# A change to a kernel

A Trainium2 kernel in raw Bass. Each change is traced through the code before it is run; then its result is given, and at the end why.

## The inputs

From the reference program:

~~~python
D_MODEL = 1024
BATCH = 1
SEQ = 256
DEPTH = 2
GRID_W = 64
CTX_LEN = 256
HEAD_DIM = 64
ROPE_THETA = 10000.0
NORM_EPS = 1e-6
Q_BLOCK = 128
NEG_INF = -1e30
ADA_CHUNKS = 6
NA_HEADS = 8
NA_WIN_H = 8
NA_WIN_W = 16
DIFF_HEADS = 4
DIFF_V_DIM = 2 * HEAD_DIM
GQA_Q_HEADS = 8
GQA_KV_HEADS = 2
GQA_GROUP = GQA_Q_HEADS // GQA_KV_HEADS
MLA_HEADS = 8
MLA_NOPE = 64
MLA_ROPE = 32
MLA_QK = MLA_NOPE + MLA_ROPE
MLA_V = 64
MLA_Q_RANK = 256
MLA_KV_RANK = 128
D_FF = 2816
N_EXPERTS = 8
TOP_K = 2
D_FF_EXPERT = 3584
MOE_BLOCK = 128
N_EVEN = (DEPTH + 1) // 2
N_ODD = DEPTH // 2
EVEN_COLS = (NA_HEADS * HEAD_DIM, NA_HEADS * HEAD_DIM, NA_HEADS * HEAD_DIM,
             DIFF_HEADS * 2 * HEAD_DIM, DIFF_HEADS * 2 * HEAD_DIM, DIFF_HEADS * DIFF_V_DIM)
ODD_COLS = (GQA_Q_HEADS * HEAD_DIM, GQA_KV_HEADS * HEAD_DIM, GQA_KV_HEADS * HEAD_DIM,
            MLA_Q_RANK, MLA_KV_RANK, MLA_ROPE)
EVEN_IN = sum(EVEN_COLS)
ODD_IN = sum(ODD_COLS)
~~~

The reference program's inputs, by name, type and shape:

~~~text
x: float32 [1, 256, 1024]
c: float32 [1, 1024]
ctx: float32 [1, 256, 1024]
c_ctx: float32 [1024]
ada_w: float32 [2, 1024, 6144]
ada_b: float32 [2, 6144]
norm1_g: float32 [2, 1024]
norm2_g: float32 [2, 1024]
ev_w_in: float32 [1, 1024, 3072]
ev_w_out: float32 [1, 1024, 1024]
na_q_g: float32 [1, 64]
na_k_g: float32 [1, 64]
na_rpb: float32 [1, 8, 15, 31]
diff_q_g: float32 [1, 64]
diff_k_g: float32 [1, 64]
diff_lq1: float32 [1, 64]
diff_lk1: float32 [1, 64]
diff_lq2: float32 [1, 64]
diff_lk2: float32 [1, 64]
diff_subln_g: float32 [1, 128]
ffn_w_gate: float32 [1, 1024, 2816]
ffn_w_up: float32 [1, 1024, 2816]
ffn_w_down: float32 [1, 2816, 1024]
od_w_in: float32 [1, 1024, 1184]
od_w_out: float32 [1, 1024, 1024]
gqa_q_g: float32 [1, 64]
gqa_k_g: float32 [1, 64]
mla_cq_g: float32 [1, 256]
mla_w_uq: float32 [1, 256, 768]
mla_ckv_g: float32 [1, 128]
mla_w_ukv: float32 [1, 128, 1024]
mla_q_g: float32 [1, 96]
mla_k_g: float32 [1, 96]
moe_router: float32 [1, 1024, 8]
moe_w1: float32 [1, 8, 1024, 3584]
moe_w3: float32 [1, 8, 1024, 3584]
moe_w2: float32 [1, 8, 3584, 1024]
~~~

## The kernel

This version passes the check below. Parts that the changes do not touch are left out, as marked.

~~~python
import math
from contextlib import ExitStack
import numpy as np
import concourse.bass as bass
from concourse import mybir
F32 = mybir.dt.float32
F32R = mybir.dt.float32r
I32 = mybir.dt.int32
ALU = mybir.AluOpType
ACT = mybir.ActivationFunctionType
AX = mybir.AxisListType
P = 128
D = 1024
KT = D // P
S_LAT = 256
S_ALL = 512
GRID_W = 64
HD = 64
NA_WIN_W = 16
# ... lines 20 to 25 left out
D_FFE = 3584
FTE = D_FFE // P
NE = 8
# ... lines 29 to 31 left out
CAP = 128
ROUNDS = -(-S_LAT // CAP)
LAM_INIT = 0.8 - 0.6 * math.exp(-0.3 * 0)
# ... lines 35 to 43 stand in the diff
UF = 2
FU = 1024
QF = 4
# ... lines 47 to 54 left out
VEC_N = _o
# ... lines 56 to 63 left out
def rope_table(dim, tile):
    pos = np.arange(tile * P, tile * P + P)
    half = dim // 4
# ... lines 67 to 74 left out
def shape_constants():
# ... lines 76 to 85 left out
    col = np.arange(GRID_W)
# ... lines 87 to 92 left out
    def __init__(self, eng, sem, reg=None, per=0):
        self.eng, self.sem, self.reg, self.per, self.n = eng, sem, reg, per, 0
    def after(self, ins):
        ins.then_inc(self.sem, 1)
        self.n += 1
        self.eng.wait_ge(self.sem, self.n if self.reg is None else self.reg * self.per + self.n)
def build_kernel(nc, a, out):
    with ExitStack() as ctx:
        def sb(name, shape, dt=F32):
            return ctx.enter_context(nc.sbuf_tensor(name, shape, dt))
        def sem(name):
            return ctx.enter_context(nc.semaphore(name))
        xT = sb("xT", [P, KT, S_ALL])
        cst = sb("cst", [P, CST_N])
        vec = sb("vec", [P, VEC_N])
# ... lines 108 to 112 left out
        ada = sb("ada", [P, 2, 48, 2])
# ... lines 114 to 124 left out
        nit = sb("nit", [P, 1], I32)
        ring012 = sb("ring", [P, RING - 1, SLOT])
# ... lines 127 to 145 left out
        whi = sb("whi", [P, URING, UNIT], F32R)
        wlo = sb("wlo", [P, URING, UNIT], F32R)
        hidr = sb("hidr", [P, 2, FTE, CAP], F32R)
        xgr = sb("xgr", [P, 2, KT, CAP], F32R)
        ytok = sb("ytok", [P, D])
        xtok = sb("xtok", [P, D])
# ... lines 152 to 158 stand in the diff
        def cv(name, lo=0, hi=None):
            o, w = CST_AT[name]
            return cst[:, o + lo:o + (w if hi is None else hi)]
# ... lines 162 to 164 left out
        ident = cv("ident")
# ... lines 166 to 189 left out
        O1 = area(12288, 2, 1024)
        btf = etab[:, :]
        htok = btf[:, 0:2 * D].rearrange("p (a b) -> p a b", b=D)
        NI = ROUNDS * NE + 1
        def tail(o, *dims):
            n = int(np.prod(dims))
            v = btf[:, 2 * D + o:2 * D + o + n]
            if len(dims) == 2:
                return v.rearrange("p (a b) -> p a b", b=dims[1])
            return v.rearrange("p (a b c) -> p a b c", b=dims[1], c=dims[2])
# ... lines 200 to 206 stand in the diff
        tn = [scr[:, 6 + i, :] for i in range(3)]
        acc = scr[:, 2:6, :]
# ... lines 209 to 250 left out
        mslot_full = [sem(f"expert_slot_full{i}") for i in range(MRING)]
        s_scond = sem("silu_cond_ready")
        d_step = sem("dve_step")
# ... lines 254 to 259 left out
        for nm in ("n00", "n01", "n10", "n11"):
# ... lines 261 to 263 left out
        for nm in ("L0", "L1", "UQ"):
# ... lines 265 to 267 left out
        for nm in ("A0", "A1"):
# ... lines 269 to 271 left out
        outp = {}
        for nm in ("O0", "O1"):
            outp[nm] = {k: sem(f"out{nm}_{k}") for k in ("done", "added")}
# ... lines 275 to 289 left out
        items_rd = sem("item_count_ready")
        z_set = sem("zeros_set")
        s_zero = sem("item_rows_cleared")
        idx_rd = sem("item_rows_ready")
# ... lines 294 to 305 stand in the diff
        m_xl = sem("expert_tokens_low_ready")
        m_hi = sem("unit_high_ready")
        m_lo = sem("unit_low_ready")
        m_pe = sem("unit_used")
        m_silu = sem("expert_silu_ready")
        m_mul = sem("expert_hidden_ready")
        m_t = sem("expert_hidden_turned")
        m_hh = sem("expert_hidden_high_ready")
        m_hl = sem("expert_hidden_low_ready")
        m_ya = sem("expert_sum_copied_by_act")
        m_yb = sem("expert_sum_copied_by_dve")
# ... lines 317 to 323 left out
        for nm, js in (("F0", range(0, 6)), ("D0", range(0, 4)), ("F0", range(6, 11)), ("D0", range(4, 8))):
# ... lines 325 to 356 left out
        for nm in ("O0", "O1"):
# ... lines 358 to 365 left out
        def v3(ap, b):
            return ap.rearrange("p (a b) -> p a b", b=b)
        units = {"L0": [], "L1": [], "UQ": []}
        nv = 0
        for j in range(6):
            for t in range(4):
                u = len(units["L0"])
                g = at["W0", j]
                un = dict(g=g, t=t, lhs=[hT[:, k, t * P:(t + 1) * P] for k in range(KT)],
                          w=[slot3(g, 512)[:, k, :] for k in range(KT)], width=512, bank=u % 4,
                          last=(t == 3), copies=[], groups=[])
# ... lines 377 to 392 left out
        for c, t in [(0, 0), (0, 1)] + [(1, t) for t in range(4)] + [(2, t) for t in range(4)]:
# ... lines 394 to 399 left out
            un = dict(g=g, t=t, lhs=[hT[:, k, t * P:(t + 1) * P] for k in range(KT)],
                      w=[wv[:, k, 0:width] for k in range(KT)], width=width, bank=b,
                      last=(t == (1 if c == 0 else 3)), copies=[], groups=[], sq=ps[b][:, 0:min(width, 512)])
# ... lines 403 to 481 left out
        def att_plan(layer):
            diffs, heads = [], []
            tiles = range(4) if layer == 0 else range(2)
            for t in tiles:
# ... lines 486 to 488 left out
                for p in range(4):
                    qs = slice(t * P, (t + 1) * P)
                    lo, hi = slice(0, 64), slice(64, 128)
# ... lines 492 to 536 left out
        ROOT_STEP = 20
        def job_at(pl, i):
# ... lines 539 to 546 stand in the diff
            def load(g, dst, src, wait=True):
                if g >= RING and wait:
                    sp.wait_ge(*released[g - RING])
                sp.dma_start(dst, src).then_inc(slot_full[slot_of(g)], 16)
            def cols(w, c0, n):
                return w[:, c0:c0 + n].rearrange("(k p) n -> p k n", p=P)
            sp.dma_start(cond[:, :], a["cond"]).then_inc(s_cond, 16)
            sp.dma_start(xT[:, :, 0:S_LAT], a["xT"].rearrange("(k p) n -> p k n", p=P)).then_inc(s_x, 16)
            sp.dma_start(xT[:, :, S_LAT:S_ALL], a["ctxT"].rearrange("(k p) n -> p k n", p=P)).then_inc(s_x, 16)
            square = {"A0a": (a["ada_w"][0], 0), "A0b": (a["ada_w"][0], 2048), "A1": (a["ada_w"][1], 0),
                      "W0": (a["ev_w_in"], 0), "O0": (a["ev_w_out"], 0), "W1": (a["od_w_in"], 0),
                      "O1": (a["od_w_out"], 0)}
            xs_rows = xs.rearrange("(n p) d -> p n d", p=P)
            for g, (nm, j) in enumerate(order):
                if nm == "F0" and 2 <= j <= 4:
                    n0, n1 = ((0, 6), (6, 12), (12, NI))[j - 2]
# ... lines 563 to 570 stand in the diff
                    w, c0 = square[nm]
                    load(g, slot3(g, 512), cols(w, c0 + 512 * j, 512))
# ... lines 573 to 585 left out
            def expert_chunk(e, c):
                m = mslot[c % MRING]
                if c < 14:
                    return m.rearrange("p (a b) -> p a b", b=QF * P), w13[c % 2][e, c // 2]
                return m.rearrange("p (a b) -> p a b", b=D), w2[e, c - 14]
            def expert_load(e, c, sem_, value):
# ... lines 592 to 626 stand in the diff
        def _(pool):
            ch = Chain(pool, p_step)
# ... lines 629 to 631 left out
            for rr in range(2):
                for h in range(8):
                    off = (h * RPB_DR + 1 - rr) * RPB_ROW + GRID_W - 1
                    pool.dma_start(bt[rr * 64:rr * 64 + 64, h, :, :],
                                   bass.AP(rp.tensor, off, [[2 * GRID_W - 2, 64], [RPB_ROW, 6], [1, 64]])).then_inc(s_bt, 16)
            pool.wait_ge(gain_rd, 1)
            def rotate(nm):
                s = proj[nm]
                for un in units[nm]:
# ... lines 641 to 673 left out
                    pool.sem_inc(s["rotated"], 1)
            def att_pool(nm):
                s, pl = att[nm], plans[nm]
                for jb in pl["jobs"]:
# ... lines 678 to 681 left out
                    for e in range(2):
                        c = (2 * i + e) % 64
                        pr = prob[2 * (i % 3) + e][:, 0:jb["nk"]]
                        pool.tensor_scalar(pr, pr, rsum[:, c:c + 1], 1.0, ALU.mult, ALU.mult).then_inc(s["scaled"], 1)
# ... lines 686 to 688 left out
            pool.memset(zeros, 0.0).then_inc(z_set, 1)
            for f in range(FT):
                pool.wait_ge(f_hh, f + 1)
                if f == 10:
                    pool.wait_ge(s_zero, 64)
# ... lines 694 to 699 left out
            pool.wait_ge(s_zero, 64)
            pool.wait_ge(idx_rd, 1)
            for t in range(2):
# ... lines 703 to 714 stand in the diff
            act.dma_start(adab[:, :, :].rearrange("p a b -> p (a b)"), a["adab"]).then_inc(s_cst, 16)
            act.dma_start(ng[:, :, :, :].rearrange("p a b c -> p (a b c)"), a["ng"]).then_inc(s_cst, 16)
            act.dma_start(cst[:, :], a["cst"]).then_inc(s_cst, 16)
            act.dma_start(vec[:, :], a["vec"].partition_broadcast(P)).then_inc(s_cst, 16)
            act.dma_start(rtr[:, :, :], a["moe_router"].rearrange("(k p) n -> p k n", p=P)).then_inc(s_cst, 16)
            act.wait_ge(s_cond, 16)
            act.activation(scond[:, :], cond[:, :], ACT.Silu).then_inc(s_scond, 1)
# ... lines 722 to 736 left out
            def proj_act(nm):
                s = proj[nm]
                def squares(un):
# ... lines 740 to 742 left out
                    else:
                        act.wait_ge(s["done"], un["x"] + 1)
# ... lines 745 to 757 left out
                def store(un):
                    v = un["v"]
                    act.wait_ge(s["turned"], v + 1)
                    bank = ps[4 + v % 2]
# ... lines 762 to 775 left out
            def att_act(nm):
                s, pl = att[nm], plans[nm]
                tiles = 0
                for i in range(NSTEP[nm]):
# ... lines 780 to 795 left out
                    if jb is not None and jb["last"]:
                        g, t = jb["group"], jb["t"]
                        bank = ps[6 + g % 2]
# ... lines 799 to 822 left out
            for k in range(KT):
                if k >= 4:
                    act.wait_ge(norm["n00"]["summed"], k - 3)
                act.activation(sq[k % 4], xT[:, k, :], ACT.Square).then_inc(norm["n00"]["square"], 1)
            act.wait_ge(eps_set, 1)
            root("n00", S_ALL, KT)
            for j in range(4):
# ... lines 830 to 832 left out
                act.activation(adar[0:2, j % 2, :], ps[j % 2][0:2, :], ACT.Copy).then_inc(ada_row, 1)
# ... lines 834 to 839 left out
            def unit_high(u):
# ... lines 841 to 845 left out
                act.activation(unit_parts(u)[0], w, ACT.Copy).then_inc(f_hi, 1)
# ... lines 847 to 855 left out
            for u in range(UF, NUF + UF + 1):
                if u - UF - 1 in up_at:
                    f = up_at[u - UF - 1]
                    act.wait_ge(mul_rd, 2 + f + 1)
                    act.activation(hidh[:, kept(f), :], hbuf[f % 2], ACT.Copy).then_inc(f_hh, 1)
                if u < NUF:
                    unit_high(u)
                if u - UF in gate_at:
# ... lines 864 to 867 left out
                    act.activation(sq[f % 2], ps[2 * (f % 2)][:, :], ACT.Silu).then_inc(silu_rd, 1)
            root("n10", S_ALL)
            shift("n10", 1, 0, S_ALL)
# ... lines 871 to 876 stand in the diff
                for hh in range(2):
                    act.wait_ge(tok_t, 2 * t + hh + 1)
                    act.activation(htok[:, t, hh * 512:(hh + 1) * 512], ps[2 * t + hh][:, :], ACT.Copy).then_inc(tok_rd, 1)
# ... lines 880 to 921 stand in the diff
            dve.memset(eps[:, :], EPS).then_inc(eps_set, 1)
            dve.wait_ge(s_cst, 80)
            for n in ("na_q_g", "diff_q_g", "gqa_q_g"):
                dve.tensor_scalar(vv(n), vv(n), HD ** -0.5, None, ALU.mult)
            dve.tensor_scalar(vv("mla_q_g"), vv("mla_q_g"), float(MLA_QK) ** -0.5, None, ALU.mult)
            dve.tensor_scalar(vv("diff_subln_g"), vv("diff_subln_g"), 1.0 - LAM_INIT, None, ALU.mult).then_inc(gain_rd, 1)
# ... lines 928 to 930 left out
            dve.tensor_reduce(lamt[:, 0:2], v3(dots[:, 0:128], 64), AX.X, ALU.add).then_inc(lam_in, 1)
# ... lines 932 to 941 left out
            def acc_step(g, par, nq, k, q, base):
# ... lines 943 to 946 left out
                col = scond[:, 2 * k + q:2 * k + q + 1]
                if k == 0:
                    ins = dve.tensor_scalar(d, w, col, None, ALU.mult)
                else:
                    dve.wait_ge(acc_st, base + nq * (k - 1) + q + 1)
# ... lines 952 to 956 left out
            def acc_take(n, m, nq):
                dve.wait_ge(sum_rd, n + 1)
                ms = slice(m, m + 4)
                dve.tensor_tensor(adam[:, ms, 0:nq], ps[6 + n % 2][:, 0:8].rearrange("p (m c) -> p m c", c=2)[:, :, 0:nq],
                                  adabm[:, ms].unsqueeze(2).to_broadcast([P, 4, nq]), ALU.add).then_inc(take_rd, 1)
# ... lines 962 to 977 left out
            def proj_dve(nm, between=lambda x: None):
# ... lines 979 to 989 left out
                def reduce(un):
                    if un["groups"]:
# ... lines 992 to 994 left out
                        for gr in un["groups"]:
                            lo, hi = gr["sq"]
# ... lines 997 to 1035 left out
            def att_dve(nm):
                s, pl = att[nm], plans[nm]
                for i in range(NSTEP[nm] + 1):
                    jb = job_at(pl, i)
                    if is_pair(jb):
                        n = jb["pair"]
                        for e in range(2):
                            c = (2 * n + e) % 64
                            bank = ps[2 * (n % 2) + e]
# ... lines 1045 to 1051 left out
                    if is_pair(jb):
# ... lines 1053 to 1058 left out
                        else:
# ... lines 1060 to 1064 left out
                            dve.scalar_tensor_tensor(out=p1, in0=p1, scalar=rsum[:, c + 1:c + 2], in1=p0,
                                                     op0=ALU.mult, op1=ALU.add).then_inc(s["mixed"], 1)
                    elif jb is not None:
# ... lines 1068 to 1071 left out
                        dve.tensor_tensor(o3, o3, vv("diff_subln_g").unsqueeze(1).to_broadcast([P, 4, P]),
                                          ALU.mult).then_inc(s["mixed"], 1)
                    jb = job_at(pl, i - LAG_PV - 1)
                    if jb is not None and jb["last"] and jb["kind"] == "diff":
# ... lines 1076 to 1078 left out
                        dve.tensor_reduce(ssf[:, 4 * t:4 * t + 4], v3(osq, P), AX.X, ALU.add).then_inc(s["ored"], 1)
                    if nm == "A0" and i == ROOT_STEP:
# ... lines 1081 to 1087 stand in the diff
                    dve.wait_ge(s["done"], d + 1)
                    for c in range(nc_):
                        tc = slice(c * S_LAT, (c + 1) * S_LAT)
                        ins = dve.scalar_tensor_tensor(out=xT[:, d, tc], in0=ps[d % 4][:, tc],
                                                       scalar=ada[:, l, 16 + d, c:c + 1], in1=xT[:, d, tc],
                                                       op0=ALU.mult, op1=ALU.add)
                    ins.then_inc(s["added"], 1)
                    dve.wait_ge(s["added"], d + 1)
                    x = xT[:, d, 0:nt]
# ... lines 1097 to 1102 stand in the diff
                        ins.then_inc(norm[after]["square"], 1)
                    else:
                        ch.after(ins)
            norm_recip("n00", S_ALL)
            dve.wait_ge(ada_tr, 4)
            dve.tensor_tensor(adam[:, 0:16, :], ps[7][:, 0:32].rearrange("p (m c) -> p m c", c=2),
                              adabm[:, 0:16].unsqueeze(2).to_broadcast([P, 16, 2]), ALU.add).then_inc(ada_rd, 1)
# ... lines 1110 to 1114 left out
            def between(x):
                n = len(units["L0"])
                for c, k, q in steps[len(steps) * x // n:len(steps) * (x + 1) // n]:
                    if k == 0 and q == 0 and c >= 2:
                        acc_take(c - 2, 16 + 4 * (c - 2), 2)
                    acc_step(at["A0b", c], c % 2, 2, k, q, c * 2 * (KT - 1))
                if x == 10:
                    bias_dve()
# ... lines 1123 to 1128 left out
            def unit_low(u):
                hi, lo = unit_parts(u)
                dve.wait_ge(f_hi, u + 1)
                dve.tensor_tensor(lo, unit_src[u][1], hi.bitcast(F32), ALU.subtract).then_inc(f_lo, 1)
            chunk_at = {first_unit("F0", c): c for c in range(FT // 2)}
            chunk_at[first_unit("D0", 4)] = FT // 2
            def modulate(v):
# ... lines 1136 to 1145 left out
                base = (KT - 1) * (8 * 2 + 2 * min(c, 4) + max(c - 4, 0))
# ... lines 1147 to 1171 left out
            for u in range(UF, NUF + UF + 1):
                if u - UF - 1 in up_at:
# ... lines 1174 to 1178 left out
                    dve.tensor_tensor(hbuf[f % 2], sq[f % 2], ps[2 * (f % 2) + 1][:, :], ALU.mult).then_inc(mul_rd, 1)
# ... lines 1180 to 1204 left out
            dve.wait_ge(take_rd, 20)
            mod(1, 1, 1)
# ... lines 1207 to 1216 stand in the diff
            rank = cv("rank").unsqueeze(1).to_broadcast([P, 2, NE])
            dve.wait_ge(rt_mm, 1)
            ch.after(dve.tensor_copy(R(0), ps[5][:, 0:2 * NE].rearrange("p (t e) -> p t e", e=NE)))
# ... lines 1220 to 1228 left out
            dve.tensor_tensor(R(5), R(2), R(4), ALU.add).then_inc(rt_sel, 1)
            dve.tensor_tensor(ro[:, 7, 0, 0:2], col[1], col[0], ALU.subtract).then_inc(rt_ein, 1)
# ... lines 1231 to 1239 left out
                ins = dve.tensor_scalar(sel[:, t, :], cv("iota"), first[:, t:t + 1], R(5)[:, t, 0:1],
                                        ALU.is_equal, ALU.mult)
# ... lines 1242 to 1246 left out
            ch.after(dve.tensor_tensor(R(15), R(13), R(4), ALU.mult))
            dve.tensor_reduce(ro[:, 22, 0, 0:2], R(14), AX.X, ALU.add)
            ch.after(dve.tensor_reduce(ro[:, 22, 1, 0:2], R(15), AX.X, ALU.add))
            dve.tensor_scalar(slot_i[:, :, :], ro[:, 22, :, 0:2], float(NE * CAP), None, ALU.add).then_inc(idx_rd, 1)
# ... lines 1251 to 1303 stand in the diff
                pe.wait_ge(slot_full[slot_of(g)], 16 * loads_upto(g))
            def norm_pe(nm, nt, total):
                s = norm[nm]
                pe.wait_ge(s["square"], 1)
                pe.matmul(ps[6][:, 0:nt], ones[:, :], total[:, 0:nt], start=True, stop=True).then_inc(s["summed"], 1)
# ... lines 1309 to 1329 left out
            def ada_sum(n, par, nq, i=None):
                pe.wait_ge(acc_rd, n + 1 if i is None else i * 2 + (n + 1))
# ... lines 1332 to 1364 left out
            def att_pe(nm):
                s, pl = att[nm], plans[nm]
                for i in range(NSTEP[nm]):
# ... lines 1368 to 1376 left out
                    if is_pair(jb):
                        n, g = jb["pair"], jb["group"]
                        bank = ps[6 + g % 2]
# ... lines 1380 to 1435 left out
            def between(x):
                for c in range(8):
                    if x == min(3 * c + 4, len(units["L0"])):
                        ada_sum(c, c % 2, 2)
# ... lines 1440 to 1504 left out
            pe.wait_ge(norm["n11"]["ready"], KT)
# ... lines 1506 to 1520 left out
            pe.matmul(ps[4][:, 0:NE], up, ch0, start=True, stop=True)
            pe.matmul(ps[4][:, NE:2 * NE], ones[:, :], ch0, start=True, stop=False)
            pe.matmul(ps[4][:, NE:2 * NE], up, ch1, start=False, stop=True)
            pe.matmul(ps[4][:, 2 * NE:3 * NE], ones[:, :], ch0, start=True, stop=False)
# ... lines 1525 to 1532 stand in the diff
                    for q in range(4):
                        d = 4 * hh + q
                        for t in range(2):
                            ins = pe.matmul(ps[4 + hh][:, q * CAP:(q + 1) * CAP], htok[:, t, d * P:(d + 1) * P],
                                            sel[:, t, :], start=(t == 0), stop=(t == 1))
                    ins.then_inc(m_gat, 1)
            def turn_tokens(n):
                pe.wait_ge(x_full, n * 16 + 16)
                for hh in range(2):
                    for q in range(4):
# ... lines 1543 to 1563 stand in the diff
                            ins = pe.matmul(bank[:, :], xgr[:, 1, kk, :], hi[:, ws], start=False, stop=(kk == KT - 1))
# ... lines 1565 to 1604 stand in the diff
    x = {k: np.asarray(v) for k, v in inputs.items()}
    def tiles(v):
# ... lines 1607 to 1609 left out
    lo = GRID_W - NA_WIN_W
# ... lines 1611 to 1634 left out
~~~

## The check

Each version is built for the chip and then run in the instruction-level simulator with its race detector on. The run must end, and the outputs must be finite and agree with the reference within bounds. A version can fail by a data race, a semaphore race, a deadlock, NaN or inf, wrong values, a read of memory that it has not written, or a refusal by the build. The simulator fills memory that was never written with NaN and refuses most reads of bytes that still belong to an earlier tile.

## Change 1, to the kernel above

~~~diff
--- before.py
+++ after.py
@@ -35,9 +35,10 @@
 RING = 4
 SLOT = 4096
 MRING = 3
-UNIT = SLOT // 2
-NU = 42
-URING = 3
+UNIT = SLOT // 4
+NU = 84
+URING = 7
+LO0 = 12
 MCH = 21
 HALF_T = (12, 10)
 NUF = 4 * (FT // 2) + 4 * 8
@@ -152,7 +153,11 @@
         hidtok = sb("hidtok", [P, 2, QF * P])
         sg = sb("sg", [P, 2, QF * P])
         sel = sb("sel", [P, 2, CAP])
+        gsel = sb("gsel", [P, 2, CAP])
+        pgT = sb("pgT", [P, S_LAT])
         slot_i = sb("slot_i", [P, 2, 2], I32)
+        slot_b = sb("slot_b", [P, 2, 2], I32)
+        picked = sb("picked", [P, D])
         xs = nc.dram_tensor("expert_tokens", ((ROUNDS * NE + 1) * CAP, D), F32, kind="Internal").ap()
         ys = nc.dram_tensor("expert_outputs", (ROUNDS * NE * CAP, D), F32, kind="Internal").ap()
         ps = [ctx.enter_context(nc.psum_tensor(f"ps{b}", [P, 512], F32)) for b in range(8)]
@@ -200,7 +205,7 @@
         ro = tail(0, 24, 2, NE)
         kn = tail(384, 3, P)
         zeros = work[:, 15360:16384]
-        pick = [[ring012[:, 0, (2 * c + t) * D:(2 * c + t + 1) * D] for t in range(2)] for c in range(2)]
+        pick = [[htok[:, 0, :], picked[:, :]], [htok[:, 1, :], vec[:, 0:D]]]
         mslot = [ring012[:, i, :] for i in (1, 2, 0)]
         sq = [scr[:, i, :] for i in range(4)]
         rt, rstd = scr[:, 4, :], scr[:, 5, :]
@@ -294,12 +299,18 @@
         xs_rd = sem("token_rows_stored")
         x_full = sem("expert_tokens_loaded")
         y_st = sem("expert_output_stored")
-        y_last = sem("last_expert_output_stored")
+        y_all = sem("outputs_before_last_item_stored")
+        bidx_rd = sem("rows_before_last_item_ready")
         pick_rd = [sem(f"choices_loaded{t}") for t in range(2)]
-        c_first = sem("first_choice_scaled")
+        c_scaled = sem("choices_scaled")
         c_both = sem("choices_summed")
         c_turn = sem("choices_turned")
-        c_add = sem("choices_added")
+        m_gsel = sem("last_item_gates_ready")
+        m_pgt = sem("last_item_gates_turned")
+        m_pg = sem("last_item_gates_copied")
+        y_half = sem("last_item_first_half_done")
+        m_sc = sem("last_item_scattered")
+        m_add = sem("last_item_added")
         m_sel = sem("expert_select_ready")
         m_gat = sem("expert_gathered")
         m_xh = sem("expert_tokens_high_ready")
@@ -539,8 +550,8 @@
             return pl["jobs"][i] if 0 <= i < len(pl["jobs"]) else None
         def is_pair(jb):
             return jb is not None and jb["kind"] != "sub"
-        def gate_of(c, t):
-            return ro[:, 19 + c, 0, t:t + 1]
+        def R(i):
+            return ro[:, i, :, :]
         block = ctx.enter_context(nc.Block())
         @block.sync
         def _(sp):
@@ -563,8 +574,8 @@
                     sp.wait_ge(z_set, 1)
                     sp.dma_start(xs_rows[:, n0:n1, :], zeros.unsqueeze(1).to_broadcast([P, n1 - n0, D])).then_inc(s_zero, 16)
                 if (nm, j) == ("F0", 5):
-                    sp.dma_start(ys[NE * CAP:, :].rearrange("(n p) d -> p n d", p=P),
-                                 zeros.unsqueeze(1).to_broadcast([P, NE, D])).then_inc(s_zero, 16)
+                    sp.dma_start(ys[(NE - 1) * CAP:, :].rearrange("(n p) d -> p n d", p=P),
+                                 zeros.unsqueeze(1).to_broadcast([P, NE + 1, D])).then_inc(s_zero, 16)
                 if (nm, j) == ("W1", 2):
                     load(g, rslot(g)[:, 0:KT * 160].rearrange("p (a b) -> p a b", b=160), cols(a["od_w_in"], 1024, 160))
                 elif nm in square:
@@ -592,35 +603,36 @@
                 sp.wait_ge(sem_, value)
                 dst, src = expert_chunk(e, c)
                 sp.dma_start(dst, src).then_inc(mslot_full[c % MRING], 16)
-            sp.sem_inc(y_st, 32)
+            sp.sem_inc(y_st, 16)
+            sp.sem_inc(m_lo, LO0)
             for c in range(MCH):
                 if c < MRING:
                     expert_load(0, c, *released[PRE - 1 - (3, 2, 0)[c]])
                 else:
-                    expert_load(0, c, m_lo, 2 * (c - MRING) + 2)
+                    expert_load(0, c, m_lo, LO0 + 4 * (c - MRING) + 4)
                 if c == 12:
                     sp.wait_ge(xs_rd, 64)
                     sp.wait_ge(m_gat, 2)
                     sp.dma_start(xtok[:, :], xs[CAP:2 * CAP, :]).then_inc(x_full, 16)
             sp.wait_ge(items_rd, 1)
-            total = sp.value_load(nit[0:1, 0:1], min_val=NE, max_val=NE * ROUNDS)
-            with sp.Fori(1, total) as n:
-                e = n % NE
+            last_n = sp.value_load(nit[0:1, 0:1], min_val=NE - 1, max_val=NE * ROUNDS - 1)
+            def item_load(n, last):
+                e = NE - 1 if last else n % NE
                 for c in range(MCH):
-                    expert_load(e, c, m_lo, n * NU + 2 * (c - MRING) + 2)
+                    expert_load(e, c, m_lo, n * NU + (LO0 + 4 * (c - MRING) + 4))
                     if c == 5:
-                        sp.wait_ge(m_ya, n + 1)
-                        sp.wait_ge(m_yb, n + 1)
+                        sp.wait_ge(m_ya, n * 1)
+                        sp.wait_ge(m_yb, n * 1)
                         sp.dma_start(ys[bass.ds((n - 1) * CAP, CAP), :], ytok[:, :]).then_inc(y_st, 16)
-                    if c == 12:
+                    if c == 12 and not last:
                         sp.wait_ge(m_gat, n * 2 + 2)
                         sp.dma_start(xtok[:, :], xs[bass.ds((n + 1) * CAP, CAP), :]).then_inc(x_full, 16)
-            sp.wait_ge(m_ya, total + 1)
-            sp.wait_ge(m_yb, total + 1)
-            sp.dma_start(ys[bass.ds((total - 1) * CAP, CAP), :], ytok[:, :]).then_inc(y_last, 16)
+            with sp.Fori(1, last_n) as n:
+                item_load(n, False)
+            item_load(last_n, True)
             outk = out.rearrange("(k p) n -> p k n", p=P)
             for i in range(4):
-                sp.wait_ge(c_add, i + 1)
+                sp.wait_ge(m_add, 4 + i + 1)
                 sp.dma_start(outk[:, 2 * i:2 * i + 2, :], xT[:, 2 * i:2 * i + 2, 0:S_LAT]).then_inc(s_out, 16)
             sp.wait_ge(s_out, 64)
         @block.gpsimd
@@ -703,12 +715,21 @@
                 for c in range(2):
                     pool.indirect_dma_start(xs, bass.IndirectOffsetOnAxis(ap=slot_i[:, c, t:t + 1], axis=0),
                                             htok[:, t, :], None).then_inc(xs_rd, 16)
-            pool.wait_ge(y_last, 16)
+            pool.wait_ge(items_rd, 1)
+            last_n = pool.value_load(nit[0:1, 0:1], min_val=NE - 1, max_val=NE * ROUNDS - 1)
+            pool.wait_ge(y_st, last_n * 16 + 16)
+            pool.sem_inc(y_all, 1)
+            pool.wait_ge(y_all, 1)
+            pool.wait_ge(xs_rd, 64)
+            pool.wait_ge(bidx_rd, 1)
             for t in range(2):
                 for c in range(2):
                     pool.indirect_dma_start(pick[c][t], None, ys,
-                                            bass.IndirectOffsetOnAxis(ap=slot_i[:, c, t:t + 1], axis=0))\
+                                            bass.IndirectOffsetOnAxis(ap=slot_b[:, c, t:t + 1], axis=0))\
                         .then_inc(pick_rd[t], 16)
+            for t in range(2):
+                pool.wait_ge(c_scaled, 2 * t + 2)
+                pool.tensor_tensor(pick[1][t], pick[1][t], pick[0][t], ALU.add).then_inc(c_both, 1)
         @block.scalar
         def _(act):
             ch = Chain(act, a_step)
@@ -871,6 +892,16 @@
             proj_act("L1")
             proj_act("UQ")
             att_act("A1")
+            def unit_hi(u, base):
+                if u % 4 == 0:
+                    c = u // 4
+                    full = 112 * (u // NU) + 16 * ((c % MCH) // MRING + 1)
+                    act.wait_ge(mslot_full[c % MRING], full if base is None else base * 112 + full)
+                act.activation(whi[:, u % URING, :], mslot[(u // 4) % MRING][:, (u % 4) * UNIT:(u % 4 + 1) * UNIT],
+                               ACT.Copy).then_inc(m_hi, 1)
+            act.wait_ge(outp["O1"]["done"], 4)
+            for u in range(URING):
+                unit_hi(u, None)
             root("n11", S_LAT)
             shift("n11", 1, 1, S_LAT)
             for t in range(2):
@@ -880,42 +911,41 @@
             act.wait_ge(rt_ein, 1)
             act.activation(ro[:, 8, 0, 0:2], ro[:, 7, 0, 0:2], ACT.Exp).then_inc(rt_ex, 1)
             act.wait_ge(items_rd, 1)
-            total = act.value_load(nit[0:1, 0:1], min_val=NE, max_val=NE * ROUNDS)
+            last_n = act.value_load(nit[0:1, 0:1], min_val=NE - 1, max_val=NE * ROUNDS - 1)
             def tokens_high(n):
                 for hh in range(2):
                     act.wait_ge(m_gat, hh + 1 if n is None else n * 2 + (hh + 1))
                     act.activation(xgr[:, 0, 4 * hh:4 * hh + 4, :], v3(ps[4 + hh][:, :], CAP), ACT.Copy)\
                        .then_inc(m_xh, 1)
-            def sum_copy(n):
-                act.wait_ge(m_pe, n * NU + URING)
+            def item_act(n, last):
+                for h in range(NU):
+                    j = (h - 4) // 8
+                    if h % 8 == 4 and 0 <= j < 7:
+                        act.wait_ge(m_pe, n * NU + (8 * j + 4))
+                        act.activation(sg[:, j % 2, :], ps[4 + 2 * (j % 2)][:, :], ACT.Silu).then_inc(m_silu, 1)
+                    j = (h - 13) // 8
+                    if h % 8 == 5 and 0 <= j < 7:
+                        act.wait_ge(m_t, n * 7 + (j + 1))
+                        act.activation(hidr[:, 0, QF * j:QF * j + QF, :], v3(ps[2 + j % 2][:, :], CAP), ACT.Copy)\
+                           .then_inc(m_hh, 1)
+                    if h == 66 and not last:
+                        tokens_high(n + 1)
+                    if last and h in (44, 46, 48, 50):
+                        t, c = (h - 44) // 4, (h - 44) // 2 % 2
+                        act.wait_ge(bidx_rd, 1)
+                        act.wait_ge(pick_rd[t], 32)
+                        act.activation(pick[c][t], pick[c][t], ACT.Copy, scale=R(1)[:, c, t:t + 1]).then_inc(c_scaled, 1)
+                    if h + URING < NU or not last:
+                        act.wait_ge(m_pe, n * NU + (h + 1))
+                        unit_hi(h + URING, n)
+                if last:
+                    act.wait_ge(y_half, 1)
                 act.wait_ge(y_st, n * 16 + 16)
                 act.activation(ytok[:, 0:512], ps[0][:, :], ACT.Copy).then_inc(m_ya, 1)
             tokens_high(None)
-            with act.Fori(0, total) as n:
-                for h in range(NU):
-                    if h == 3:
-                        sum_copy(n)
-                    j = (h - 6) // 4
-                    if h % 4 == 2 and 0 <= j < 7:
-                        act.wait_ge(m_pe, n * NU + (4 * j + 4 + URING))
-                        act.activation(sg[:, j % 2, :], ps[4 + 2 * (j % 2)][:, :], ACT.Silu).then_inc(m_silu, 1)
-                    j = (h - 10) // 4
-                    if h % 4 == 2 and 0 <= j < 7:
-                        act.wait_ge(m_t, n * 7 + (j + 1))
-                        act.activation(hidr[:, 0, QF * j:QF * j + QF, :], v3(ps[2 + j % 2][:, :], CAP), ACT.Copy)\
-                           .then_inc(m_hh, 1)
-                    if h == 37:
-                        tokens_high(n + 1)
-                    if h % 2 == 0:
-                        c = h // 2
-                        act.wait_ge(mslot_full[c % MRING], n * 112 + 16 * (c // MRING + 1))
-                    act.wait_ge(m_pe, n * NU + (h + 1))
-                    act.activation(whi[:, h % URING, :], mslot[(h // 2) % MRING][:, (h % 2) * UNIT:(h % 2 + 1) * UNIT],
-                                   ACT.Copy).then_inc(m_hi, 1)
-            sum_copy(total)
-            for t in range(2):
-                act.wait_ge(pick_rd[t], 32)
-                act.activation(pick[0][t], pick[0][t], ACT.Copy, scale=gate_of(0, t)).then_inc(c_first, 1)
+            with act.Fori(0, last_n) as n:
+                item_act(n, False)
+            item_act(last_n, True)
         @block.vector
         def _(dve):
             ch = Chain(dve, d_step)
@@ -1081,7 +1111,7 @@
                         dve.wait_ge(s["oroot"], 1)
                         ch.after(dve.reciprocal(rs8[:, 0:2, :], rt8[:, 0:2, :]))
                 dve.wait_ge(s["pv"], len(pl["pairs"]))
-            def out_dve(nm, l, nc_, after):
+            def out_dve(nm, l, nc_, after, between=lambda d: None):
                 s = outp[nm]
                 nt = nc_ * S_LAT
                 for d in range(KT):
@@ -1097,6 +1127,8 @@
                     if d == 0:
                         ch.after(dve.tensor_tensor(sq[0][:, 0:nt], x, x, ALU.mult))
                         continue
+                    if d >= 4:
+                        between(d - 1)
                     ch.after(dve.tensor_tensor(sq[1][:, 0:nt], x, x, ALU.mult))
                     ins = dve.tensor_tensor(sq[0][:, 0:nt], sq[0][:, 0:nt], sq[1][:, 0:nt], ALU.add)
                     if d == KT - 1:
@@ -1207,10 +1239,15 @@
             proj_dve("L1")
             proj_dve("UQ")
             att_dve("A1")
-            out_dve("O1", 1, 1, "n11")
+            def unit_lo(u, base):
+                dve.wait_ge(m_hi, u + 1 if base is None else base * NU + (u + 1))
+                dve.tensor_tensor(wlo[:, u % URING, :], mslot[(u // 4) % MRING][:, (u % 4) * UNIT:(u % 4 + 1) * UNIT],
+                                  whi[:, u % URING, :].bitcast(F32), ALU.subtract).then_inc(m_lo, 1)
+            def first_units(d):
+                for u in ((0, 1), (2, 3), (4, 5), (6,))[d - 3]:
+                    unit_lo(u, None)
+            out_dve("O1", 1, 1, "n11", first_units)
             norm_dve("n11", 1, 1, S_LAT)
-            def R(i):
-                return ro[:, i, :, :]
             def B(ap):
                 return ap.unsqueeze(2).to_broadcast([P, 2, NE])
             col = [ro[:, 16 + i, 0, 0:2] for i in range(8)]
@@ -1251,53 +1288,76 @@
             ch.after(dve.reduce_max(col[5][:, 0:1], ps[4][:, 2 * NE:3 * NE], AX.X))
             ch.after(dve.tensor_scalar(col[5][:, 1:2], col[5][:, 0:1], float(CAP), float(NE), ALU.is_gt, ALU.mult))
             assert ROUNDS == 2
-            dve.tensor_scalar(nit[:, 0:1], col[5][:, 1:2], float(NE), None, ALU.add).then_inc(items_rd, 1)
+            dve.tensor_scalar(nit[:, 0:1], col[5][:, 1:2], float(NE - 1), None, ALU.add).then_inc(items_rd, 1)
             dve.wait_ge(items_rd, 1)
-            total = dve.value_load(nit[0:1, 0:1], min_val=NE, max_val=NE * ROUNDS)
-            dve.sem_inc(m_mul, 2)
+            last_n = dve.value_load(nit[0:1, 0:1], min_val=NE - 1, max_val=NE * ROUNDS - 1)
             def tokens_low(n):
                 for hh in range(2):
                     dve.wait_ge(m_xh, hh + 1 if n is None else n * 2 + (hh + 1))
                     dve.tensor_tensor(xgr[:, 1, 4 * hh:4 * hh + 4, :], v3(ps[4 + hh][:, :], CAP),
                                       xgr[:, 0, 4 * hh:4 * hh + 4, :].bitcast(F32), ALU.subtract).then_inc(m_xl, 1)
-            def sum_copy(n):
-                dve.wait_ge(m_pe, n * NU + URING)
-                dve.wait_ge(y_st, n * 16 + 16)
-                dve.tensor_copy(ytok[:, 512:1024], ps[1][:, :]).then_inc(m_yb, 1)
-            tokens_low(None)
-            with dve.Fori(0, total) as n:
+            def last_choices():
+                thr = ro[:, 0, 0, 0:1]
+                keep = R(3)[:, :, 0:2]
+                ch.after(dve.tensor_scalar(thr, col[5][:, 1:2], float(CAP), -float(CAP), ALU.mult, ALU.add))
+                ch.after(dve.tensor_scalar(keep, ro[:, 22, :, 0:2], thr, None, ALU.is_lt))
+                dve.scalar_tensor_tensor(out=slot_b[:, :, :], in0=ro[:, 22, :, 0:2], scalar=float(NE * CAP), in1=keep,
+                                         op0=ALU.add, op1=ALU.mult)
+                ch.after(dve.tensor_tensor(R(1)[:, :, 0:2], keep, ro[:, 19:21, 0, 0:2], ALU.mult))
+                dve.tensor_scalar(R(6)[:, :, 0], R(13)[:, :, NE - 1], thr, None, ALU.subtract).then_inc(bidx_rd, 1)
+                ch.after(dve.tensor_tensor(R(9)[:, :, 0], R(2)[:, :, NE - 1], col[3], ALU.mult))
+                ch.after(dve.tensor_tensor(R(10)[:, :, 0], R(4)[:, :, NE - 1], col[4], ALU.mult))
+                ch.after(dve.tensor_tensor(R(11)[:, :, 0], R(9)[:, :, 0], R(10)[:, :, 0], ALU.add))
+                for t in range(2):
+                    ins = dve.tensor_scalar(gsel[:, t, :], cv("iota"), R(6)[:, t, 0:1], R(11)[:, t, 0:1],
+                                            ALU.is_equal, ALU.mult)
+                ins.then_inc(m_gsel, 1)
+            def item_dve(n, last):
                 for h in range(NU):
-                    if h == 3:
-                        sum_copy(n)
-                    j = (h - 6) // 4
-                    if h % 4 == 2 and 0 <= j < 7:
+                    if last and h == 2:
+                        last_choices()
+                    j = (h - 8) // 8
+                    if h % 8 == 0 and 0 <= j < 7:
                         dve.wait_ge(m_silu, n * 7 + (j + 1))
                         dve.tensor_tensor(hidtok[:, j % 2, :], sg[:, j % 2, :], ps[5 + 2 * (j % 2)][:, :], ALU.mult)\
                            .then_inc(m_mul, 1)
-                    j = (h - 10) // 4
-                    if h % 4 == 2 and 0 <= j < 7:
+                    j = (h - 13) // 8
+                    if h % 8 == 5 and 0 <= j < 7:
                         dve.wait_ge(m_hh, n * 7 + (j + 1))
                         hs = slice(QF * j, QF * j + QF)
                         dve.tensor_tensor(hidr[:, 1, hs, :], v3(ps[2 + j % 2][:, :], CAP),
                                           hidr[:, 0, hs, :].bitcast(F32), ALU.subtract).then_inc(m_hl, 1)
-                    if h == 37:
+                    if h == 67 and not last:
                         tokens_low(n + 1)
-                    dve.wait_ge(m_hi, n * NU + (h + 1))
-                    dve.tensor_tensor(wlo[:, h % URING, :], mslot[(h // 2) % MRING][:, (h % 2) * UNIT:(h % 2 + 1) * UNIT],
-                                      whi[:, h % URING, :].bitcast(F32), ALU.subtract).then_inc(m_lo, 1)
-            sum_copy(total)
-            for t in range(2):
-                dve.wait_ge(pick_rd[t], 32)
-                dve.wait_ge(c_first, t + 1)
-                dve.scalar_tensor_tensor(out=pick[1][t], in0=pick[1][t], scalar=gate_of(1, t), in1=pick[0][t],
-                                         op0=ALU.mult, op1=ALU.add).then_inc(c_both, 1)
-            for d in range(KT):
-                dve.wait_ge(c_turn, KT + (d | 1) + 1)
-                ins = dve.scalar_tensor_tensor(out=xT[:, d, 0:S_LAT], in0=ps[d // 2][:, (d % 2) * S_LAT:(d % 2 + 1) * S_LAT],
-                                               scalar=ada[:, 1, 40 + d, 0:1], in1=xT[:, d, 0:S_LAT],
-                                               op0=ALU.mult, op1=ALU.add)
-                if d % 2 == 1:
-                    ins.then_inc(c_add, 1)
+                    if last and h == 67:
+                        dve.wait_ge(m_pgt, 1)
+                        dve.tensor_copy(pgT[:, :], ps[2][:, 0:S_LAT]).then_inc(m_pg, 1)
+                    if h + URING < NU or not last:
+                        unit_lo(h + URING, n)
+                if not last:
+                    dve.wait_ge(y_st, n * 16 + 16)
+                    dve.tensor_copy(ytok[:, 512:1024], ps[1][:, :]).then_inc(m_yb, 1)
+            def add(bank, i):
+                for q in range(2):
+                    d = 2 * i + q
+                    ins = dve.scalar_tensor_tensor(out=xT[:, d, 0:S_LAT], in0=ps[bank][:, q * S_LAT:(q + 1) * S_LAT],
+                                                   scalar=ada[:, 1, 40 + d, 0:1], in1=xT[:, d, 0:S_LAT],
+                                                   op0=ALU.mult, op1=ALU.add)
+                return ins
+            tokens_low(None)
+            with dve.Fori(0, last_n) as n:
+                item_dve(n, False)
+            item_dve(last_n, True)
+            for i in range(4):
+                dve.wait_ge(c_turn, KT + 2 * i + 2)
+                add(4 + i, i).then_inc(m_add, 1)
+            dve.wait_ge(m_pe, last_n * NU + NU)
+            dve.wait_ge(y_st, last_n * 16 + 16)
+            dve.tensor_copy(ytok[:, 512:1024], ps[1][:, :]).then_inc(m_yb, 1)
+            for i in range(4):
+                dve.wait_ge(m_sc, i + 1)
+                dve.wait_ge(m_add, i + 1)
+                add((2, 3, 0, 1)[i], i).then_inc(m_add, 1)
         @block.tensor
         def _(pe):
             def arrived(g):
@@ -1525,8 +1585,7 @@
             pe.matmul(ps[4][:, 2 * NE:3 * NE], ones[:, :], ch1, start=False, stop=True).then_inc(rt_pos, 1)
             pe.wait_ge(tok_rd, 4)
             pe.wait_ge(items_rd, 1)
-            total = pe.value_load(nit[0:1, 0:1], min_val=NE, max_val=NE * ROUNDS)
-            pe.sem_inc(m_pe, URING)
+            last_n = pe.value_load(nit[0:1, 0:1], min_val=NE - 1, max_val=NE * ROUNDS - 1)
             def gather_first():
                 pe.wait_ge(m_sel, 1)
                 for hh in range(2):
@@ -1543,21 +1602,25 @@
                         d = 4 * hh + q
                         ins = pe.transpose(ps[4 + hh][:, q * CAP:(q + 1) * CAP], xtok[:, d * P:(d + 1) * P], ident)
                     ins.then_inc(m_gat, 1)
-            gather_first()
-            with pe.Fori(0, total) as n:
+            def turn_choices(t):
+                pe.wait_ge(c_both, t + 1)
+                for d in range(KT):
+                    o = (d % 2) * S_LAT + t * P
+                    pe.transpose(ps[4 + d // 2][:, o:o + P], pick[1][t][:, d * P:(d + 1) * P], ident).then_inc(c_turn, 1)
+            def item_pe(n, last):
                 for h in range(NU):
-                    c, half = h // 2, h % 2
+                    c, part4 = h // 4, h % 4
                     hi, lo = whi[:, h % URING, :], wlo[:, h % URING, :]
                     if h == 0:
                         pe.wait_ge(m_xl, n * 2 + 2)
-                    pe.wait_ge(m_lo, n * NU + (h + 1))
+                    pe.wait_ge(m_lo, n * NU + (LO0 + h + 1))
                     if c < 14:
                         j, part = c // 2, c % 2
-                        if part == 0 and half == 0 and j != 1:
-                            pe.wait_ge(m_mul, n * 7 + (2 if j == 0 else j + 1))
+                        if part == 0 and part4 == 0 and j >= 2:
+                            pe.wait_ge(m_mul, n * 7 + (j - 1))
                         bank = ps[4 + 2 * (j % 2) + part]
-                        for k in range(4):
-                            kk = 4 * half + k
+                        for k in range(2):
+                            kk = 2 * part4 + k
                             ws = slice(k * 512, (k + 1) * 512)
                             pe.matmul(bank[:, :], xgr[:, 0, kk, :], hi[:, ws], start=(kk == 0), stop=False)
                             pe.matmul(bank[:, :], xgr[:, 0, kk, :], lo[:, ws], start=False, stop=False)
@@ -1565,40 +1628,50 @@
                         ins.then_inc(m_pe, 1)
                     else:
                         j = c - 14
-                        if h == 28:
-                            pe.wait_ge(m_ya, n + 1)
-                            pe.wait_ge(m_yb, n + 1)
-                        if half == 0:
+                        if part4 == 0:
                             pe.wait_ge(m_hl, n * 7 + (j + 1))
-                        for q in range(2):
-                            f = QF * j + 2 * half + q
-                            for z in range(2):
-                                ws = slice(q * D + z * 512, q * D + z * 512 + 512)
-                                pe.matmul(ps[z][:, :], hidr[:, 0, f, :], hi[:, ws], start=(f == 0), stop=False)
-                                pe.matmul(ps[z][:, :], hidr[:, 0, f, :], lo[:, ws], start=False, stop=False)
-                                ins = pe.matmul(ps[z][:, :], hidr[:, 1, f, :], hi[:, ws], start=False,
-                                                stop=(f == FTE - 1))
+                        f = QF * j + part4
+                        for z in range(2):
+                            ws = slice(z * 512, z * 512 + 512)
+                            pe.matmul(ps[z][:, :], hidr[:, 0, f, :], hi[:, ws], start=(f == 0), stop=False)
+                            pe.matmul(ps[z][:, :], hidr[:, 0, f, :], lo[:, ws], start=False, stop=False)
+                            ins = pe.matmul(ps[z][:, :], hidr[:, 1, f, :], hi[:, ws], start=False, stop=(f == FTE - 1))
+                            if last and h == NU - 1 and z == 0:
+                                ins.then_inc(y_half, 1)
                         ins.then_inc(m_pe, 1)
-                    j = (h - 6) // 4
-                    if h % 4 == 2 and 0 <= j < 7:
-                        pe.wait_ge(m_mul, n * 7 + (j + 3))
+                    j = (h - 11) // 8
+                    if h % 8 == 3 and 0 <= j < 7:
+                        pe.wait_ge(m_mul, n * 7 + (j + 1))
                         if j >= 2:
                             pe.wait_ge(m_hl, n * 7 + (j - 1))
                         for q in range(QF):
                             ins = pe.transpose(ps[2 + j % 2][:, q * P:(q + 1) * P], hidtok[:, j % 2, q * P:(q + 1) * P],
                                                ident)
                         ins.then_inc(m_t, 1)
-                    if h == 32:
-                        pe.wait_ge(m_mul, n * 7 + 9)
+                    if h == 63 and not last:
                         turn_tokens(n)
-            for t in range(2):
-                pe.wait_ge(c_both, t + 1)
-                if t == 0:
-                    pe.wait_ge(m_ya, total + 1)
-                    pe.wait_ge(m_yb, total + 1)
-                for d in range(KT):
-                    o = (d % 2) * S_LAT + t * P
-                    pe.transpose(ps[d // 2][:, o:o + P], pick[1][t][:, d * P:(d + 1) * P], ident).then_inc(c_turn, 1)
+                    if last and h == 65:
+                        pe.wait_ge(m_gsel, 1)
+                        pe.wait_ge(m_hl, n * 7 + 7)
+                        for t in range(2):
+                            ins = pe.transpose(ps[2][:, t * P:(t + 1) * P], gsel[:, t, :], ident)
+                        ins.then_inc(m_pgt, 1)
+                    if last and h in (67, 71):
+                        turn_choices((h - 67) // 4)
+            gather_first()
+            with pe.Fori(0, last_n) as n:
+                item_pe(n, False)
+            item_pe(last_n, True)
+            pe.wait_ge(m_pg, 1)
+            for d in range(KT):
+                if d == 0:
+                    pe.wait_ge(m_ya, last_n + 1)
+                if d == 4:
+                    pe.wait_ge(m_yb, last_n + 1)
+                ins = pe.matmul(ps[(2, 3, 0, 1)[d // 2]][:, (d % 2) * S_LAT:(d % 2 + 1) * S_LAT],
+                                ytok[:, d * P:(d + 1) * P], pgT[:, :], start=True, stop=True)
+                if d % 2 == 1:
+                    ins.then_inc(m_sc, 1)
 def kernel(**inputs):
     import concourse.bacc as _bacc
     from concourse.bass_utils import run_bass_kernel_spmd as _run
~~~

### Trace

1. The hunks, in order.
- Constants: UNIT 1024, NU 84, URING 7, LO0 12.
- SBUF: `gsel`, `pgT`, `slot_b`, `picked` are added.
- `pick` moves from ring slot 0 to `htok`, `picked` and `vec[:, 0:D]`.
- Semaphores: `y_last`, `c_first`, `c_add` go; `y_all`, `bidx_rd`, `c_scaled`, `m_gsel`, `m_pgt`, `m_pg`, `y_half`, `m_sc`, `m_add` come.
- `R` becomes global and `gate_of` goes.
- The `ys` clear covers nine blocks.
- SP: `y_st` preset 16, `m_lo` preset 12, last item peeled.
- Pool: gathers through `slot_b`, sums the choices.
- ACT and DVE: units 0 to 6 prefetched during O1; both loops shifted seven units ahead; DVE adds in two passes.
- PE: the m_ya/m_yb wait at h 28 and the m_pe preset go; choices turned in banks 4 to 7; scatter matmul in banks 2, 3, 0, 1.

2. Space. Growth is 2·(7·1024 − 3·2048)·4 = 8192 bytes for `whi` and `wlo`, 1024 for `gsel`, 1024 for `pgT`, 4096 for `picked`, 16 for `slot_b`: 14352 bytes. The allocations of `work`, `scr`, `etab` and others are left out, so no total can be formed. The lines that give VEC_N its value and those of `unit_parts` are left out too. This stays a residual risk.

3. Weight slots. Can SP overwrite a chunk too soon? For c=3 it waits m_lo ≥ 16, which is 12 + 4 units, the whole of chunk 0. For c=20 it waits 84, which is 72 units, the end of chunk 17. For item 1, c=0 it waits 84 + 12 − 12 + 4 = 88, which is 76 units, the end of chunk 18, the same slot. In `unit_hi`, u=84 gives c=21 and full = 112 + 16, the eighth load of that slot. Closed.

4. Does the preset of m_lo make an ambiguous wait? `sp.sem_inc(m_lo, LO0)` precedes the first expert load. DVE's first increment needs m_hi, which needs mslot_full from that load, so the 12 always comes first. PE's first wait, 13, means one unit. `y_st` is preset on SP before any store, and each later store waits for m_ya and m_yb, whose copies waited for all earlier stores. One store is in flight at a time. Closed.

5. Unit ring. ACT writes unit h+7 after m_pe ≥ n·84+h+1. At h=0 it replaces unit 0 after PE used it; at h=40, unit 40; at h=83, u=90 replaces unit 83. 84 is divisible by 7, so indices persist across items. DVE writes `wlo` after that unit's m_hi, which follows the same PE wait. PE used the old unit only after m_lo, so DVE's read of old `whi` is also finished. Closed.

6. Prefetch. Could it deadlock? ACT waits for O1 done ≥ 4, then takes units 0 to 6, all in chunks 0 and 1. `between(d - 1)` runs for d=4..7, indices 0..3, seven units. PE needs O1 adds already made by DVE for d=0..3, and SP needs only `released` entries for these chunks. DVE at d=4 waits m_hi 1 and ACT can supply it. SP then stops at c=4 (20, eight units) until PE starts; the printed code needs no other SP work before that. Closed.

7. Gate and up banks. Silu j waits m_pe 8j+4, exactly part 0. DVE's product at h=8j+8 has no m_pe wait: does it read bank 5 or 7 early? Its preceding `unit_lo` is unit 8j+14, whose m_hi came after ACT waited m_pe ≥ 8j+8. That is all of part 1. PE for j≥2 waits m_mul j−1, so product j−2 has released the banks. For j=0 and 1 of the next item, PE already waited for product 6 at h=59. The preset of m_mul is gone together with the offset of 2. Closed.

8. Hidden transposes. PE transposes at 8j+11, ACT copies at 8j+13, DVE subtracts at 8j+13. For j=0 this is 11, 13, 13; for j=6 it is 59, 61, 61, before PE h=80 wants m_hl 7. ACT and DVE have supplied units through 8j+19 by then, so PE can reach 8j+11. Bank reuse waits m_hl j−1, and j=0, 1 of the next item follow PE's earlier wait for 7. Closed.

9. Next tokens. PE turns them at h=63 after product 6, ACT copies at 66, DVE at 67, and the next h=0 waits m_xl. `xgr` was last read at h=55. m_gat reaches (n+1)·2+2. Closed.

10. Banks 0 and 1. Was a needed wait lost at h=28? PE's first write is now h=56 and needs m_lo of unit 56, issued by DVE in this item after the previous `ytok` copy. ACT's m_hi for it also follows its copy; the Trainium skill calls both queues strict FIFO. DVE's copy has no m_pe wait, but `unit_lo(90)` follows ACT's m_pe ≥ 84. In the last item ACT has y_half on bank 0, and DVE waits m_pe last_n·84+84 for bank 1. Closed.

11. Item counts. `last_n` is 7 or 15. SP runs 1..last_n−1 and then the last; item 0 is outside. The peeled item always has e=7. It stores last_n−1 at c=5, and `y_st` ends at 16+16·last_n, the value Pool awaits. The `ys` clear starts at row 896 and has 1152 rows, nine blocks. Pool's s_zero wait precedes xs_rd, so the clear lands before any overlapping store. Closed.

12. Choices. thr is −128 or 896; with the offset of 1024 used in `slot_i`, keep means slot < 896 or < 1920, exactly the blocks before the last item. Unkept entries read row 0, which item 0 stored, with gate 0. `R(1)[:, c, t:t+1]` matches the [c, t] order of ro 22 and 19:21. `gsel` subtracts thr from R(13) at expert 7: −128..−1 becomes 0..127, and 896..1023 too. An earlier-round token goes negative and matches nothing. The lines that make R(13) are left out; `slot_i` supports the offset. Dependent steps have `ch.after` between them.

13. Gather destinations. `htok` was read by the scatters (Pool waits xs_rd 64) and by `gather_first` (covered by y_st through items 0 on). DVE's printed `vec` reads are earlier than its item copies. Each `pick_rd[t]` gets 32 from two gathers, ACT scales at h=44..50, Pool sums after c_scaled 2 and 4, all in SBUF. Could ACT stall for ever at h=44? The store it depends on is SP's at c=5, which needs twelve units and the previous copies. It cannot.

14. Final banks. PE h=65 waits m_hl 7 before bank 2 gets the turned gates; DVE at h=67 copies to `pgT`. Choices fill banks 4 to 7 at 67 and 71, all silu and product reads being finished. DVE waits c_turn 10, 12, 14, 16. The scatter is K=128 rows of `ytok` by 256 tokens; m_ya covers d=0..3 and bank 0, m_yb covers d=4..7 and bank 1, m_pg covers bank 2, m_hl 7 covers bank 3. A second start in one bank clears only bits, per the Trainium skill's PSUM page, and nothing accumulates there. DVE's second adds wait m_sc and m_add i+1; SP waits 5..8. Closed.

15. Weighing. No ordering or value fault is met in the printed lines. The riskiest access is DVE's product reading bank 5 or 7 without its own PE wait, closed by `unit_hi(h + URING, n)` behind `act.wait_ge(m_pe, n * NU + (h + 1))`. What remains is space and the unseen `unit_parts`. The forecast is a pass.

Verdict before the run: it passes the check (chance of passing: 73 in 100).

### Result

The version passed the check. It also gave the right result on a Trainium2 chip.

## Why change 1 passed

A near version failed with a data race:

~~~text
RaceCondition: Single-core race (core 0)
READ(nit) without proper synchronization with prior op WRITE(nit) which is DVE instruction #997, but this READ is only synchronized with DVE instructions through #994.
Prior Instruction I-5048 : DVE TensorScalarPtr wait:S[dve_step]>=180 out=[dt.int32@nit_set:[[1, 128], [1, 1]]] in=[dt.float32@etab_set+2385:[[3072, 128], [1, 1]], 7] op0=AluOpType.add reverse0=False op1=AluOpType.bypass reverse1=False apply_transpose=False is_tensor_scalar_addr=False is_scalar_tensor_tensor=False is_tensor_tensor_scan=False negate_second_output=False  update:S[item_count_ready]++1
[cut]
~~~

From that version to this one:

~~~diff
--- before.py
+++ after.py
@@ -575,6 +575,6 @@
                     sp.dma_start(xs_rows[:, n0:n1, :], zeros.unsqueeze(1).to_broadcast([P, n1 - n0, D])).then_inc(s_zero, 16)
                 if (nm, j) == ("F0", 5):
-                    sp.dma_start(ys[NE * CAP:, :].rearrange("(n p) d -> p n d", p=P),
-                                 zeros.unsqueeze(1).to_broadcast([P, NE, D])).then_inc(s_zero, 16)
+                    sp.dma_start(ys[(NE - 1) * CAP:, :].rearrange("(n p) d -> p n d", p=P),
+                                 zeros.unsqueeze(1).to_broadcast([P, NE + 1, D])).then_inc(s_zero, 16)
                 if (nm, j) == ("W1", 2):
                     load(g, rslot(g)[:, 0:KT * 160].rearrange("p (a b) -> p a b", b=160), cols(a["od_w_in"], 1024, 160))
@@ -716,4 +716,5 @@
                     pool.indirect_dma_start(xs, bass.IndirectOffsetOnAxis(ap=slot_i[:, c, t:t + 1], axis=0),
                                             htok[:, t, :], None).then_inc(xs_rd, 16)
+            pool.wait_ge(items_rd, 1)
             last_n = pool.value_load(nit[0:1, 0:1], min_val=NE - 1, max_val=NE * ROUNDS - 1)
             pool.wait_ge(y_st, last_n * 16 + 16)
@@ -932,4 +933,5 @@
                     if last and h in (44, 46, 48, 50):
                         t, c = (h - 44) // 4, (h - 44) // 2 % 2
+                        act.wait_ge(bidx_rd, 1)
                         act.wait_ge(pick_rd[t], 32)
                         act.activation(pick[c][t], pick[c][t], ACT.Copy, scale=R(1)[:, c, t:t + 1]).then_inc(c_scaled, 1)
@@ -944,5 +946,4 @@
             with act.Fori(0, last_n) as n:
                 item_act(n, False)
-            act.wait_ge(bidx_rd, 1)
             item_act(last_n, True)
         @block.vector
~~~

The new access that could most easily have broken is Pool's `value_load(nit[0:1, 0:1], ...)`. DVE writes `nit` with the instruction that ends in `.then_inc(items_rd, 1)`. Pool's earlier wait, `pool.wait_ge(idx_rd, 1)`, only covers DVE up to the `slot_i` write. After that write DVE still issues `reduce_max`, a `tensor_scalar` into `col[5][:, 1:2]`, and then the `nit` write. The passing version places `pool.wait_ge(items_rd, 1)` directly before the load.

The near version lacks that line. Its message names the write as DVE #997 with `update:S[item_count_ready]++1`, and says the read is ordered only through #994. Three instructions after `slot_i` is exactly `nit`, so #994 is likely the `slot_i` write and the reader is likely Pool's load; the message names neither. SP, ACT, PE and DVE each wait on `items_rd` before their own loads. Without the wait Pool could take a stale count and wait for the wrong `y_st` value; that consequence was not run.

The rule is that a wait on a semaphore raised by the write itself, or by a later compute instruction of the writing engine, orders another engine's read after that write; a wait on one raised by an earlier instruction does not. The message shows a case of it, and the Trainium skill's architecture page says that engines synchronise only through semaphores.

The trace in hindsight. The forecast was right. Steps 3 to 14 closed the slot, bank and count risks, and their numbers recount. The gap is in steps 11 and 13: they use `last_n` for Pool's `y_st` wait and gathers but never ask who orders Pool's read of `nit`, the access the near version got wrong. Step 15 named DVE's product as the riskiest access instead.

The result settles step 2's space doubt and the unseen `unit_parts`. Step 6 on the O1 adds, step 12 on `R(13)` and step 13 on `vec` rested partly on left-out lines; the pass supports them in the simulator, and the chip gave the right result in its run.

To carry over. When a change gives an engine a new `value_load` of a count that another engine computes, check that this engine waits on the semaphore raised by the count's own write; a wait on an earlier result from the same producer does not cover it.
